# A change to a kernel

A Trainium2 kernel in raw Bass. Each change is traced through the code before it is run; then its result is given, and at the end why.

## The inputs

From the reference program:

~~~python
D_MODEL = 1024
BATCH = 1
SEQ = 256
DEPTH = 1
HEAD_DIM = 64
ATT_WIDTH = D_MODEL // 2
RWKV_WIDTH = D_MODEL - ATT_WIDTH
ATT_HEADS = ATT_WIDTH // HEAD_DIM
RWKV_HEADS = RWKV_WIDTH // HEAD_DIM
MIX_WIDTH = ATT_WIDTH + RWKV_WIDTH
DILATED_PATTERNS = ((128, 1), (512, 4), (2048, 16))
DECAY_LORA = 64
AAA_LORA = 64
GATE_LORA = 128
SHIFT_WIDTH = 3 * RWKV_WIDTH + DECAY_LORA + AAA_LORA + GATE_LORA
IN_WIDTH = 3 * ATT_WIDTH + SHIFT_WIDTH
PEER_N_KEYS = 128
PEER_N_EXPERTS = PEER_N_KEYS * PEER_N_KEYS
PEER_HEADS = 8
PEER_KEY_DIM = 256
PEER_TOPK = 16
PEER_TOKEN_BLOCK = 128
NORM_EPS = 1e-6
LNX_EPS = 64e-5
MASK_VALUE = -1e30
DEPTH_2 = 2
ROPE_THETA = 10000.0
GM_HEADS = D_MODEL // 2 // HEAD_DIM
GM_CHUNK = 128
NSA_HEADS = D_MODEL // 2 // HEAD_DIM
NSA_KV = NSA_HEADS // 4
NSA_HPG = NSA_HEADS // NSA_KV
CMP_LEN = 32
CMP_STRIDE = 16
SEL_BLOCK = 64
SEL_TOPN = 8
WINDOW = 512
Q_BLOCK = 128
POOL_WIDTH = D_MODEL // 2
POOL_WINDOWS = (2, 4, 8, 16)
S5_GROUP_CH = 16
def setup_inputs(seed=0):
    out = dict(first_inputs(seed))
    for name, value in second_inputs(seed + 1).items():
        if name != "x":
            out[name + "_2"] = value
    return out
def setup_inputs(seed=0):
    import zlib
    import numpy as np
    out = dict(_drawn_inputs(seed))
    spreads = {}
    factors = {'norm1_g': 2.911,
     'q_norm_g': 8.0,
     'k_norm_g': 8.0,
     'w_decay_up': 5.082,
     'k_k': 3.239,
     'lnx_g': 5.521,
     'lnx_b': 31.437,
     'norm2_g': 7.29}
    for name, (base, spread) in spreads.items():
        noise = np.random.default_rng([zlib.crc32(name.encode()), seed]).standard_normal(out[name].shape)
        drawn = base * np.exp(spread * noise) if base else spread * noise
        out[name] = __import__('jax').numpy.asarray(drawn.astype(out[name].dtype))
    for name, factor in factors.items():
        out[name] = (out[name] * factor).astype(out[name].dtype)
    return out
~~~

## The kernel

This version passes the check below. Parts that the changes do not touch are left out, as marked.

~~~python
from collections import namedtuple
from contextlib import ExitStack, contextmanager
import numpy as np
import concourse.bass as bass
from concourse import mybir
F32 = mybir.dt.float32
F32R = mybir.dt.float32r
U32 = mybir.dt.uint32
ACT = mybir.ActivationFunctionType
ALU = mybir.AluOpType
AXX = mybir.AxisListType.X
P = 128
S = 256
# ... lines 14 to 16 left out
HD = 64
NH = 8
# ... lines 19 to 21 left out
LINE = 32
# ... lines 23 to 48 left out
HALF = P // 2
LEVELS = (2, 4, 8, 16, 32)
# ... lines 51 to 78 left out
        after = (j > i) if d == 0 else (j < i)
# ... lines 80 to 103 left out
def build(nc, A):
    with ExitStack() as ctx:
        def sb(name, shape, dt=F32, where=ctx):
            return where.enter_context(nc.sbuf_tensor(name, shape, dt))
# ... lines 108 to 123 left out
        ps = ctx.enter_context(nc.psum_tensor("ps", [P, 8, 512], F32))
# ... lines 125 to 131 left out
        sets = [[sem(f"stage{j}_{i}") for i in range(44)] for j in range(2)]
# ... lines 133 to 141 left out
        def stage(clear=()):
            mine, other = sets[stages[0] % 2], sets[1 - stages[0] % 2]
            again = stages[0] > 0
            stages[0] += 1
            with nc.Block() as block:
                if again:
                    @block.gpsimd
                    def _(pool):
                        pool.sem_clear(range(other[0].num, other[0].num + len(other)))
                        if clear:
                            pool.sem_clear(range(clear[0].num, clear[0].num + len(clear)))
                yield block, mine
# ... lines 154 to 175 left out
        def product(out, tile, k, source, start, stop, turns=0, token_major=False, src=None):
# ... lines 177 to 179 left out
            for p, (a, b) in enumerate(((0, 0), (0, 1), (1, 0))):
                left, right = (source[b], w[a]) if token_major else (w[a], source[b])
                last = nc.tensor.matmul(out, left, right, start=(start and p == 0), stop=(stop and p == 2),
                                        skip_group_check=True)
            return last
        def product_both(out, tile, k, source, start, stop):
            n = split_no(tile) % PAIRS
            cols = slice(k * P, (k + 1) * P)
            nc.tensor.matmul(out, wh[:, n, cols], source.rearrange("p a t -> p (a t)"), start=start, stop=stop,
                             skip_group_check=True)
            return nc.tensor.matmul(out[:, 0:S], wl[:, n, cols], source[:, 0, :], start=False, stop=stop,
                                    skip_group_check=True)
        def split_high(act, src, gain, done):
            for k in range(KT):
                nc.scalar.activation(srch[:, k, :], src[:, k, :], ACT.Copy, scale=gain(k) if gain else 1.0
                                     ).then_inc(done, 1)
        def split_low(dve, src, gain, high_part, done):
            for k in range(KT):
                dve.wait_ge(high_part, k + 1)
                nc.vector.scalar_tensor_tensor(srcl[:, k, :], src[:, k, :], gain(k) if gain else 1.0,
                                               srch[:, k, :].bitcast(F32), ALU.mult, ALU.subtract).then_inc(done, 1)
# ... lines 201 to 204 left out
        def mean_square(pe, squared, summed, bank=7):
# ... lines 206 to 209 left out
        def sum_squares(pe, squared, begin, end):
            for k in range(begin, end):
                if squared:
                    pe.wait_ge(squared, k + 1)
                last = nc.tensor.matmul(ps[:, 7, 0:S], mat("ones"), sq[:, k, :], start=(k == 0), stop=(k == KT - 1),
                                        skip_group_check=True)
            return last
        def take_rstd(dve, summed, scaled, root, inverted, bank=7):
# ... lines 218 to 234 left out
        def inc(ins):
            ins.then_inc(table_steps, table_n.one())
# ... lines 237 to 391 left out
        def projection(tmp, names, count, src, evacuate, tok_count=0, tok_evacuate=None, gain=None, copies=False, norm=None,
# ... lines 393 to 407 left out
                def bank(i):
# ... lines 409 to 421 left out
                def scalar(act):
# ... lines 423 to 455 left out
                    begin = tok_count
                    if not tok_count:
                        copy_low(0)
                        begin = 1
# ... lines 460 to 486 left out
                def tensor(pe):
# ... lines 488 to 491 left out
                    for i in range(tok_count):
# ... lines 493 to 495 left out
                        for k in range(KT // 2):
# ... lines 497 to 499 left out
                            for t in range(TT):
                                begins, ends = i % 2 == 0 and k == 0, i % 2 == 1 and k == KT // 2 - 1
# ... lines 502 to 516 left out
                    begin = tok_count
# ... lines 518 to 532 left out
                def vector(dve):
# ... lines 534 to 590 left out
                    begin = tok_count
                    if not tok_count:
                        out(0)
                        begin = 1
# ... lines 595 to 645 left out
        def feed_forward(tmp, names):
# ... lines 647 to 858 left out
            done, squares = counter(), [0]
# ... lines 860 to 961 left out
        def attention(pairs, out, tag, loads=None, given=None):
            NP = len(pairs)
            WIDE = max(sum(u["w"]) for u in pairs)
            ends = [p for p in range(NP) if p == NP - 1 or pairs[p + 1]["j"] != pairs[p]["j"]]
# ... lines 966 to 977 left out
            with ExitStack() as tmp, stage() as (block, (scored, shifted, maxed, exped, probs_ready, turned, turned_back,
# ... lines 979 to 992 left out
                def _(pe):
# ... lines 994 to 1002 left out
                    def turn(p):
                        u = pairs[p]
                        pe.wait_ge(probs_ready, p + 1)
                        for x in range(2):
                            if p:
                                pe.wait_ge(turned_back, 2 * p - 1 + x)
                            for kt, tokens, n, at in blocks(u)[0]:
                                for m, t in enumerate(tokens):
                                    dst = ps[0:n, 4 + x, at + m * P:at + (m + 1) * P]
                                    begin = columns(u, t).start + kt * P
# ... lines 1013 to 1018 left out
                    def mix_in(p):
# ... lines 1020 to 1028 left out
                        for kt, tokens, n, at in blocks(u)[0]:
                            for x in range(2):
                                last = nc.tensor.matmul(ps[x * HD:(x + 1) * HD, 6 + group % 2, tokens[0] * P:S],
# ... lines 1032 to 1034 left out
                                                        skip_group_check=True)
# ... lines 1036 to 1044 left out
                def _(dve):
                    n = counter()
                    def shift(p):
# ... lines 1048 to 1064 left out
                        if small[p]:
                            dve.wait_ge(maxed, 2 * p + 2)
                            each = own.rearrange("p x (t n) -> p x t n", t=TT)
# ... lines 1068 to 1071 left out
                    def weigh(p):
# ... lines 1073 to 1084 left out
                        if u["w"][0] == u["w"][1]:
                            each = own.rearrange("p x (t n) -> p x t n", t=TT)
# ... lines 1087 to 1111 left out
                def _(act):
# ... lines 1113 to 1134 left out
                    def copy_out(group):
                        act.wait_ge(mixed, ends[group] + 1)
# ... lines 1137 to 1145 left out
                    for step in range(NP + 4):
# ... lines 1147 to 1150 left out
                        if step >= 4 and step - 4 in ends:
                            copy_out(ends.index(step - 4))
# ... lines 1153 to 1156 left out
        alpha, beta, kappa, rho = (sb(n, [P, 2, 4, S], where=wkv) for n in ("alpha", "beta", "kappa", "rho"))
# ... lines 1158 to 1162 left out
        def late_slot(i):
            slot = i % LATE_RING
            if i >= ADA_LATE - LATE_MORE:
                return rho[:, i - (ADA_LATE - LATE_MORE)].rearrange("p a t -> p (a t)")
            return (alpha, beta, kappa)[slot // 2][:, slot % 2].rearrange("p a t -> p (a t)")
# ... lines 1168 to 1180 left out
        bias = sb("bias", [P, NH, TT, S], where=attn)
        def load_bias(sp):
            sp.dma_start(mats[:, 1:, :], A["mats"][:, 1:, :]).then_inc(mats_in, 16)
            sp.dma_start(lora, A["lora_up"]).then_inc(lora_in, 16)
            for h in range(NH):
# ... lines 1186 to 1193 left out
        with ExitStack() as tmp, stage() as (block, (squared, summed, scaled, root, inverted, spread, c0_ready, c_ready,
# ... lines 1195 to 1202 left out
            def shifted(i):
                return rho[:, i // 4, i % 4, :] if i < 8 else shift_rest[:, i - 8, :]
            @block.sync
            def _(sp):
                for i in range(LATE_W_IN + LATE_RING, LATE_PREP):
                    late_load(sp, i)
                sp.wait_ge(table_in, 16 * NH)
# ... lines 1210 to 1254 left out
            def _(dve):
# ... lines 1256 to 1282 left out
                for b, name in enumerate(("q_norm_g", "k_norm_g")):
                    cols = slice(1024 * b, 1024 * b + 1024)
# ... lines 1285 to 1307 left out
        v_tok = vtok
# ... lines 1309 to 1315 left out
        ends = sb("ends", [P, 2, 4, 2], where=feat)
        with stage() as (block, (squashed, g_squashed, raised_w, raised_a, sig_w, sig_a, v, omka_ready, sq_ready, summed,
                                 kk_ready, kk_root, kk_inverted, spread, kk_scaled, kd_in, kb_ready, cum_done, exps,
                                 carry_in, late_copied, late_turned, mod_in, gated, g_done, bonus_sum, v_turned, v_copied,
# ... lines 1320 to 1335 left out
            def _(pe):
# ... lines 1337 to 1340 left out
                def decay_bias(d, c):
                    nc.tensor.matmul(ps[:, W_BANK[d] + c, :], mat("ones")[0:1, :],
                                     decay_row[0:1, 2 * d:2 * d + 2, :].rearrange(flat), start=True, stop=False,
                                     skip_group_check=True)
                def decay_product(d, c):
                    nc.tensor.matmul(ps[:, W_BANK[d] + c, :], zT[0:64, 20, c * P:(c + 1) * P], lora[0:64, d, :],
                                     start=False, stop=True, skip_group_check=True).then_inc(raised_w, 1)
# ... lines 1348 to 1353 left out
                def turn_chunk(bank, src, c):
                    for j in range(4):
                        last = nc.tensor.transpose(ps[:, bank, j * P:(j + 1) * P], src[:, j, c * P:(c + 1) * P],
# ... lines 1357 to 1403 left out
                pe.wait_ge(g_done, 1)
# ... lines 1405 to 1418 left out
            def _(act):
# ... lines 1420 to 1437 left out
                for d in range(2):
# ... lines 1439 to 1443 left out
                    nc.scalar.activation(chunks(rho[:, d]), own, ACT.Exp, scale=-sign).then_inc(exps, 1)
                    nc.scalar.activation(chunks(alpha[:, d]), other, ACT.Exp, scale=-sign if d == 0 else DECAY
                                         ).then_inc(exps, 1)
                    nc.scalar.activation(ends[:, d], ps[:, CUM_BANK:CUM_BANK + 4, P - 1:3 * P + 1:2 * P + 1], ACT.Copy
# ... lines 1448 to 1451 left out
                nc.scalar.activation(gT[:, :, :].rearrange(flat), both, ACT.Copy).then_inc(g_done, 1)
                act.wait_ge(carry_in, 2)
                nc.scalar.activation(carry[:, :, :], carry[:, :, :], ACT.Exp, scale=-DECAY)
                for c in range(TT):
                    act.wait_ge(v_turned, c + 1)
                    nc.scalar.activation(v_tok[:, c, :], ps[:, (0, 7)[c], :], ACT.Copy).then_inc(v_copied, 1)
# ... lines 1458 to 1461 left out
            def _(dve):
                n = counter()
                def carry_over(d):
                    dve.wait_ge(ends_in, d + 1)
                    nc.vector.tensor_tensor(carry[:, d, :], ends[:, d, :, 0], ends[:, d, :, 1], ALU.subtract
                                            ).then_inc(carry_in, 1)
                def scaled_by_decay(d):
# ... lines 1469 to 1473 left out
                    nc.vector.tensor_tensor(rho[:, d], rho[:, d], rT, ALU.mult)
                    dve.wait_ge(exps, 3 * d + 3)
                    nc.vector.tensor_tensor(alpha[:, d], alpha[:, d], kk[:, :, :], ALU.mult)
# ... lines 1477 to 1519 left out
        states = [sb(f"state{d}", [P, NH, HD], where=solve) for d in range(2)]
        cross = sb("cross", [P, NH, HALF], where=solve)
        Y, Lm = ([sb(f"{n}{d}", [P, NH, HALF], where=solve) for d in range(2)] for n in ("prod", "lower"))
        def full(tensor, at):
            return tensor[:, at:at + 4, :].rearrange("p a (b t) -> p (a b) t", t=P)
        def halved(tensor, at):
            return tensor[:, at:at + 2, :].rearrange("p a (b t) -> p (a b) t", t=HALF)
        MT, N1 = [full(hT, 0), full(sq, 0)], [full(hT, 4), full(sq, 4)]
        N2 = [full(zT, 0), full(zT, 8)]
        LT, X, XT = [halved(zT, 4), halved(zT, 12)], [halved(zT, 6), halved(zT, 14)], [halved(mix, 4), halved(mix, 6)]
        G, SA = LT, X
        heads = "p h t -> p (h t)"
        def half_mat(name, d, part=slice(0, P)):
            return mats[part, MAT[name], d * HALF:(d + 1) * HALF]
        def every_head(m, n=NH):
            return m.unsqueeze(1).broadcast_to([m.shape[0], n, m.shape[1]])
        def place_of(h):
            return h % 2 * 4 + h // 2
        def rows(h):
            return slice(HD * (h % 2), HD * (h % 2) + HD)
        def half_rows(b):
            return slice(HALF * b, HALF * b + HALF)
# ... lines 1542 to 1548 stand in the diff
                xt_masked = each[38:40]
                Y_BANK, X_BANK, XT_BANK, G_BANK = ((b, 4 + b) for b in range(4))
                LAST = len(LEVELS) - 1
                def bank_heads(d, b, n=HALF):
                    return ps[:, 4 * d + b, 0:NH * HALF].rearrange("p (h t) -> p h t", t=n)
                @block.tensor
                def _(pe):
                    def block(d, bank, to, left, right, of, at):
                        return nc.tensor.matmul(ps[half_rows(to), bank, at * HALF:(at + 1) * HALF],
                                                left[half_rows(of), at, :], right[half_rows(of), at, :], start=True,
                                                stop=True)
                    def lower_product(d):
                        for at in range(NH):
# ... lines 1562 to 1564 left out
                    def inverse_products(d, last_level):
                        for at in range(NH):
                            for b in range(2):
                                if not last_level:
                                    x_last = block(d, X_BANK[d], b, XT[d], Y[d], 1 - b, at)
                                last = block(d, XT_BANK[d], 1 - b, Y[d], XT[d], 1 - b, at)
                            if at == NH - 1 and not last_level:
                                x_last.then_inc(x_done[d], 1)
                        last.then_inc(xt_done[d], 1)
                    def extra(lv, q):
                        left, right = ((kappa, alpha), (beta, rho), (kappa, rho))[lv]
                        turn = 2 * lv + q
                        if turn:
                            for d in range(2):
                                pe.wait_ge(masked[d], turn)
                        for j in range(4):
                            for d in range(2):
                                r = rows(q ^ d)
                                last = nc.tensor.matmul(ps[:, G_BANK[d], j * P:(j + 1) * P], left[r, d, j, cols[d]],
                                                        right[r, d, j, cols[d]], start=True, stop=True)
                        last.then_inc(extra_done, 1)
                    def of_states(bank, left, swapped):
                        for d in range(2):
                            both_heads = states[d][:, :, :].rearrange("p (q j) e -> p j q e", q=2)
                            for j in range(4):
                                for b in range(2) if swapped else (None,):
                                    r = slice(0, P) if b is None else half_rows(1 - b)
                                    tokens = cols[d] if b is None else slice(cols[d].start + b * HALF,
                                                                             cols[d].start + (b + 1) * HALF)
# ... lines 1594 to 1618 stand in the diff
                                                    beta[rows(h), d, h // 2, cols[d]],
                                                    alpha[rows(h), d, h // 2, cols[d]], start=True, stop=True)
                        last.then_inc(lt_done, 1)
                        for j in range(4):
                            for n, (left, right) in enumerate(((alpha, beta), (beta, alpha))):
                                for h in (2 * j, 2 * j + 1):
                                    for b in range(2):
                                        mine = slice(chunk[d] * P + b * HALF, chunk[d] * P + (b + 1) * HALF)
                                        last = nc.tensor.matmul(
                                            ps[half_rows(b ^ n), 4 * d + 2 + h % 2, (4 * n + j) * HALF:(4 * n + j + 1) * HALF],
                                            left[rows(h), d, j, mine], right[rows(h), d, j, mine], start=True, stop=True)
                        last.then_inc(x0_done, 1)
                    for lv in range(len(LEVELS)):
                        for d in range(2):
                            if lv == 0:
                                pe.wait_ge(cross_ready[d], 1)
                            pe.wait_ge(level_in[d], lv + 1)
                            pe.wait_ge(x_ready[d], lv + 1)
                            lower_product(d)
                            if lv == 0 and d == 0:
                                for e in range(2):
                                    pe.wait_ge(x0_masked[e], 2)
                                    pe.wait_ge(xt_masked[e], 1)
                                extra(0, 0)
                        if lv in (1, 2):
                            extra(lv, 0)
# ... lines 1645 to 1658 stand in the diff
                        for d in range(2):
                            r, other = half_rows(d ^ b), half_rows(1 - (d ^ b))
                            if turn == 0:
                                pe.wait_ge(xt_ready[d], len(LEVELS) + 1)
                                pe.wait_ge(early_ready[d], 1)
                            else:
                                pe.wait_ge(late_ready[d], 1)
                            for at in range(NH):
                                last = nc.tensor.matmul(ps[r, Y_BANK[d], at * HALF:(at + 1) * HALF], XT[d][other, at, :],
                                                        G[d][other, at, :], start=True, stop=True)
                            last.then_inc(u_done[d], 1)
                        if turn == 0:
                            for d in range(2):
                                early = half_rows(d)
                                pe.wait_ge(sa_ready[d], 1)
                                for at in range(NH):
                                    last = nc.tensor.matmul(ps[early, G_BANK[d], at * HALF:(at + 1) * HALF],
                                                            cross[early, at, :], SA[d][early, at, :], start=False,
                                                            stop=True, skip_group_check=True)
# ... lines 1678 to 1686 stand in the diff
                                hv = slice(h * HD, (h + 1) * HD)
                                dst = ps[rows(h), XT_BANK[d], h // 2 * HD:(h // 2 + 1) * HD]
                                nc.tensor.matmul(dst, bk_tok[:, d, 0, hv], SA[d][:, place_of(h), :], start=True, stop=False)
                                last = nc.tensor.matmul(dst, bk_tok[:, d, 1, hv], v_tok[:, chunk[d], hv], start=False,
                                                        stop=True)
                            last.then_inc(state_ready[d], 1)
                @block.scalar
                def _(act):
                    for d in range(2):
                        early, late = half_rows(d), half_rows(1 - d)
                        act.wait_ge(lt_done, d + 1)
                        for b in range(2):
                            r = half_rows(b)
# ... lines 1700 to 1705 left out
                    for lv in range(len(LEVELS)):
                        for d in range(2):
                            act.wait_ge(y_done[d], lv + 1)
                            if lv:
                                act.wait_ge(xt_done[d], lv)
                            nc.scalar.activation(Y[d][:, :, :], bank_heads(d, 0), ACT.Copy).then_inc(y_copied[d], 1)
                    for d in range(2):
                        early_at = half_rows(1 - d)
                        act.wait_ge(g_done[d], 1)
# ... lines 1715 to 1717 left out
                    for d in range(2):
                        late_at = half_rows(d)
# ... lines 1720 to 1723 left out
                def _(pool):
# ... lines 1725 to 1730 left out
                    for lv in range(1, len(LEVELS)):
                        for d in range(2):
                            pool.wait_ge(y_done[d], lv)
                            lower(d, LEVELS[lv]).then_inc(level_in[d], 1)
                @block.vector
                def _(dve):
                    def mask_extra(lv, q):
                        dst, mask = ((MT, "strict"), (N1, "upto"), (N2, "upto"))[lv]
                        dve.wait_ge(extra_done, 2 * lv + q + 1)
                        for d in range(2):
                            at = 4 * (q ^ d)
                            nc.vector.tensor_tensor(dst[d][:, at:at + 4, :],
                                                    ps[:, G_BANK[d], :].rearrange("p (h t) -> p h t", t=P),
                                                    every_head(mat(f"{mask}{d}"), 4), ALU.mult).then_inc(masked[d], 1)
                    if first_chunk:
# ... lines 1746 to 1748 left out
                    for d in range(2):
                        dve.wait_ge(x0_done, d + 1)
                        for q in range(2):
                            nc.vector.tensor_tensor(X[d][:, 4 * q:4 * q + 4, :],
                                                    ps[:, 4 * d + 2 + q, 0:4 * HALF].rearrange("p (h t) -> p h t", t=HALF),
# ... lines 1754 to 1758 left out
                        nc.vector.tensor_tensor(XT[d][:, :, :].rearrange("p (q h) t -> p q h t", q=2),
                                                ps[:, 4 * d + 2:4 * d + 4, 4 * HALF:8 * HALF].rearrange(
                                                    "p q (h t) -> p q h t", t=HALF),
                                                half_mat("half_level1", d).unsqueeze(1).unsqueeze(1).broadcast_to(
                                                    [P, 2, 4, HALF]), ALU.mult).then_inc(xt_masked[d], 1)
# ... lines 1764 to 1767 left out
                    for lv in range(len(LEVELS)):
                        if lv < 3:
                            mask_extra(lv, 0)
                        for d in range(2):
                            for matrix, bank, done, ready in ((X, 1, x_done, x_ready), (XT, 2, xt_done, xt_ready)):
                                if matrix is X and lv == LAST:
                                    continue
                                dve.wait_ge(done[d], lv + 1)
                                dve.wait_ge(ready[d], lv + 1)
                                nc.vector.tensor_tensor(matrix[d][:, :, :], matrix[d][:, :, :], bank_heads(d, bank),
                                                        ALU.subtract).then_inc(ready[d], 1)
                        if lv < 3:
                            mask_extra(lv, 1)
                    for turn in range(2):
                        for d in range(2):
                            r = half_rows(d ^ turn)
                            dve.wait_ge(u_done[d], turn + 1)
                            nc.vector.tensor_scalar(SA[d][r, :, :].rearrange(heads), ps[r, Y_BANK[d], :], -1.0, None,
                                                    ALU.mult).then_inc(sa_ready[d], 1)
                    for d in range(2):
                        dve.wait_ge(y_ready[d], 1)
                        mine = ysum[:, chunk[d], :].rearrange("p (j q e) -> p q j e", q=2, e=HD)
                        new = ps[:, X_BANK[d], :].rearrange("p (q j e) -> p q j e", q=2, e=HD)
                        if first_chunk:
# ... lines 1792 to 1794 left out
                    if first_chunk:
# ... lines 1796 to 1803 left out
        with ExitStack() as tmp, stage() as (block, (v, centred, squared, root, normed, turned, root_in, *_)):
# ... lines 1805 to 1860 left out
        best = sb("best", [P, TT, NH, TOPK], where=peer)
        digits = sb("digits", [P, TOPK], where=peer)
        scores = [free[:, :, :].rearrange("p k t -> p (k t)").rearrange("p (s h n) -> p s h n", s=2, h=NH)
# ... lines 1864 to 1866 left out
        HEADS = TT * NH
# ... lines 1868 to 1872 left out
        with ExitStack() as tmp, stage() as (block, (counted, exp_in, exped, gates_done, dotted, gelued, weighed,
# ... lines 1874 to 1900 left out
            sb("beside_srcs2", [P, LINE // 4])
# ... lines 1902 to 1914 left out
            cmp_gate = sb("cmp_gate", [P, TT, NH], where=nsa)
# ... lines 1916 to 1921 left out
            ws = sb("ws", [P, NH, P], where=gates_in)
# ... lines 1923 to 1931 left out
            sb("beside_hid", [P, 3 * LINE // 4], where=tmp_even)
# ... lines 1933 to 1936 left out
            def ahead_of(head):
                return head + 3 if head else NH
# ... lines 1939 to 1975 left out
            def _(pe):
                def query(i):
# ... lines 1978 to 1981 left out
                    def constants():
# ... lines 1983 to 1986 left out
                        for k in range(KT):
                            cols = slice(k * P, (k + 1) * P)
                            nc.tensor.matmul(const_columns(i), wh[:, n, cols], shifts[:, k, :], start=(k == 0),
                                             stop=False, skip_group_check=True)
                            last = nc.tensor.matmul(const_columns(i), wl[:, n, cols], shifts[:, k, :], start=False,
                                                    stop=(k == KT - 1), skip_group_check=True)
# ... lines 1993 to 2036 left out
                def turn(t):
                    pe.wait_ge(query_out, T_QUERY)
                    pe.wait_ge(score_copied, 2 * NH)
# ... lines 2040 to 2044 left out
                for s in range(TT * SLOTS):
# ... lines 2046 to 2049 left out
                    for half in range(2):
                        last = nc.tensor.matmul(y_part(t, half), diag[:, s % DIAGS, :],
                                                row[:, s % ROWS, D + half * 512:D + (half + 1) * 512],
                                                start=(slot == 0), stop=(slot == SLOTS - 1), skip_group_check=True)
# ... lines 2054 to 2065 left out
                    if ahead < NH:
# ... lines 2067 to 2183 left out
            def _(dve):
                n = counter()
                def choose(head, meanwhile):
# ... lines 2187 to 2192 left out
                    def top16(units):
                        for u, (values, out, places) in enumerate(units):
                            settle(u)
                            nc.vector.max(out[:, 0:8], values).then_inc(chosen, n.one())
                        for values, out, places in units:
                            settle(len(units) - 1)
                            nc.vector.max_index(places[:, 0:8], out[:, 0:8], values).then_inc(chosen, n.one())
                        for values, out, places in units:
                            settle(len(units) - 1)
                            nc.vector.match_replace(values, out[:, 0:8], values, -3e38).then_inc(chosen, n.one())
                        for values, out, places in units:
                            settle(len(units) - 1)
                            nc.vector.max(out[:, 8:16], values).then_inc(chosen, n.one())
                        for values, out, places in units:
                            settle(len(units) - 1)
                            nc.vector.max_index(places[:, 8:16], out[:, 8:16], values).then_inc(chosen, n.one())
# ... lines 2209 to 2539 left out
        def double(pool, size, parts, until, first):
# ... lines 2541 to 2543 left out
            each = S5T // parts
            for part in range(parts):
                of = slice(part * each, (part + 1) * each)
# ... lines 2547 to 2626 left out
        def quarter(i):
            return slice(32 * i, 32 * i + 32)
# ... lines 2629 to 2641 left out
        def odd_mixer(tmp, names, came, ffn_written, decay_rows, b_views, work):
# ... lines 2643 to 2679 left out
            def tensor(pe):
# ... lines 2681 to 2693 left out
                def tok(i):
                    pe.wait_ge(tiles_freed, first + FEATURES + i + 1)
                    for k in range(KT // 2):
                        src_k = i % 2 * (KT // 2) + k
                        for t in range(TT):
                            cols = slice(t * P, (t + 1) * P)
# ... lines 2700 to 2709 left out
                def feed(g):
# ... lines 2711 to 2713 left out
                    for c in range(2):
                        for n, (left, odd_step) in enumerate(((s5_b, 1), (s5_bl, 0))):
                            for i in range(4):
                                last = nc.tensor.matmul(ps[:, i, c * PAIRED:(c + 1) * PAIRED], left[quarter(i), g, c, :],
                                                        step_of(g, i, odd_step), start=(n == 0), stop=(n == 1))
                    last.then_inc(fed, 1)
                def read_out(g):
                    terms = ((b1, 0, turned, 2 * g + 1), (b2, 0, turned, 2 * g + 2), (b3, 1, crossed, 2 * g + 1),
                             (b4, 1, crossed, 2 * g + 2))
                    for i in range(4):
                        nc.tensor.matmul(ps[quarter(i), 4 + g, 0:PAIRED], s5_cb[quarter(i), g, :], step_of(g, i, 0),
                                         start=True, stop=False, skip_group_check=True)
                    for n, (b, part, ready, count) in enumerate(terms):
                        pe.wait_ge(ready, count)
                        for i in range(4):
                            nc.tensor.matmul(ps[quarter(i), 4 + g, PAIRED:S], s5_c[:, part, 4 * g + i, :], b[:, i, :],
                                             start=False, stop=(n == 3), skip_group_check=True)
                        for i in range(4):
                            last = nc.tensor.matmul(ps[quarter(i), 4 + g, 1:PAIRED], s5_cl[:, part, 4 * g + i, :],
                                                    b[:, i, 0:PAIRED - 1], start=False, stop=(n == 3),
                                                    skip_group_check=True)
                    last.then_inc(out_ready, 1)
                def pool_of(pair):
                    pe.wait_ge(tok_out, pair + 1)
                    for g in (2 * pair, 2 * pair + 1):
                        chans = slice(g * P, (g + 1) * P)
                        bank = pool_bank(g)
                        nc.tensor.matmul(bank[:, 0:P], ozt[:, 0, chans], band[:, g, 0:P], start=True, stop=True,
                                         skip_group_check=True)
                        nc.tensor.matmul(bank[:, P:S], ozt[:, 1, chans], band[:, g, P:S], start=True, stop=False,
                                         skip_group_check=True)
                        last = nc.tensor.matmul(bank[:, P:P + WIDEST], ozt[:, 0, chans], band[:, g, S:S + WIDEST],
                                                start=False, stop=True, skip_group_check=True)
# ... lines 2747 to 2977 left out
                    tt(b3, zre[:, g % 2], table(wim, g), ALU.mult).then_inc(crossed, 1)
                    tt(b4, zim[:, g % 2], table(wre, g), ALU.mult).then_inc(crossed, 1)
            return Part(sync, scalar, tensor, vector, gpsimd, given, sums_to)
        with ExitStack() as tmp, stage() as (block, names):
            every = iter(names + late)
            def some(n):
                return [next(every) for _ in range(n)]
            def out_names():
                free, high_sem, low_sem, squares, copied, written = some(6)
                return [free, high_sem, low_sem, squares, None, None, None, None, copied, None, None, written, None]
            work = sb("out_low", [P, 2, S], where=tmp), sb("out_whole", [P, 2, S], where=tmp)
# ... lines 2989 to 2994 stand in the diff
                             aside=dict(sync=load_s5, gpsimd=start_tables, vector=lambda dve: None))
            ffn2 = add_layer(gain=norm_w(1, 0), source=srcs2, came=ffn1.given, give=(srcs2, norm_w(1, 1)),
                             aside=dict(sync=lambda sp: None, gpsimd=tables_gpsimd, vector=tables_vector))
            gu, gu_low, hid, *_ = buffers
            more_decay = sb("more_decay", [P, 2, S], where=tmp)
            def by_tiles(tensor):
                return tensor.rearrange("p a t -> p (a t)").rearrange("p (i t) -> p i t", t=PAIRED)
            mixer = odd_mixer(tmp, some(28), ffn2.given, lambda pe: first_banks_written(pe, 2),
                              [by_tiles(part[:, :, :]) for part in (work[1], more_decay)],
                              [by_tiles(part[:, half]) for part in (gu, gu_low) for half in range(2)],
# ... lines 3005 to 3071 left out
def layout(a):
# ... lines 3073 to 3117 left out
    first = (np.arange(P) < HALF).astype(np.float32)[:, None]
# ... lines 3119 to 3144 left out
    slopes = np.exp2(-8.0 * (np.arange(NH, dtype=np.float32) + 1) / NH).astype(np.float32)
# ... lines 3146 to 3177 left out
~~~

## The check

Each version is built for the chip and then run in the instruction-level simulator with its race detector on. The run must end, and the outputs must be finite and agree with the reference within bounds. A version can fail by a data race, a semaphore race, a deadlock, NaN or inf, wrong values, a read of memory that it has not written, or a refusal by the build. The simulator fills memory that was never written with NaN and refuses most reads of bytes that still belong to an earlier tile.

## Change 1, to the kernel above

~~~diff
--- before.py
+++ after.py
@@ -1542,7 +1542,7 @@
         for first_chunk in (True, False):
             chunk = [0, 1] if first_chunk else [1, 0]
             cols = [slice(c * P, c * P + P) for c in chunk]
-            with stage() as (block, (lt_done, x0_done, extra_done, w, *each)):
+            with stage() as (block, (lt_done, x0_done, extra_done, blocks_done, *each)):
                 (lt_ready, cross_ready, level_in, x_ready, xt_ready, y_done, y_copied, x_done, xt_done, masked, g_done,
                  early_ready, u_done, sa_ready, late_done, late_ready, y_ready, state_ready,
                  x0_masked) = (each[2 * i:2 * i + 2] for i in range(19))
@@ -1594,25 +1594,28 @@
                                     nc.tensor.matmul(ps[r, bank[d], :].rearrange("p (q j e) -> p j q e", q=2, e=HD)[:, j],
                                                      left[:, d, j, tokens], both_heads[:, j], start=(j == 0), stop=False,
                                                      skip_group_check=True)
-                    def triangles(bank, matrix, right, begun, swapped, ends):
-                        def put(d, h, of, t, begin):
-                            at = place_of(h)
-                            return nc.tensor.matmul(ps[half_rows(1 - t if swapped else t), bank[d], at * HD:(at + 1) * HD],
-                                                    matrix[d][of, at, t * HALF:(t + 1) * HALF], right(d, h)[of], start=begin,
-                                                    stop=ends, skip_group_check=True)
-                        for h in range(NH):
-                            begin = h == 0 and not begun
-                            put(0, h, slice(0, P), 1, begin)
-                            put(1, h, slice(0, P), 0, begin)
-                            first = put(0, h, half_rows(0), 0, begin)
-                            second = put(1, h, half_rows(1), 1, begin)
-                        return first, second
-                    def values(d, h):
-                        return v_tok[:, chunk[d], h * HD:(h + 1) * HD]
-                    def with_states(bank, left, matrix, swapped):
+                    def block_of_values(bank, matrix, d, h, s, t, swapped, begin):
+                        at = place_of(h)
+                        return nc.tensor.matmul(ps[half_rows(1 - t if swapped else t), bank[d], at * HD:(at + 1) * HD],
+                                                matrix[d][half_rows(s), at, t * HALF:(t + 1) * HALF],
+                                                v_tok[half_rows(s), chunk[d], h * HD:(h + 1) * HD], start=begin, stop=False,
+                                                skip_group_check=True)
+                    def first_blocks(bank, left, matrix, swapped):
                         if not first_chunk:
                             of_states(bank, left, swapped)
-                        return triangles(bank, matrix, values, not first_chunk, swapped, False)
+                        for h in range(NH):
+                            begin = first_chunk and h == 0
+                            last = [block_of_values(bank, matrix, d, h, s, t, swapped, begin)
+                                    for d, s, t in ((1, 1, 0), (0, 0, 0), (0, 1, 1))]
+                        for ins in last:
+                            ins.then_inc(blocks_done, 1)
+                    def second_blocks(bank, matrix, swapped, term):
+                        pe.wait_ge(blocks_done, 3 * term)
+                        for h in range(NH):
+                            block_of_values(bank, matrix, 1, h, 0, 0, swapped, False)
+                            second = block_of_values(bank, matrix, 1, h, 1, 1, swapped, first_chunk and h == 0)
+                            first = block_of_values(bank, matrix, 0, h, 0, 1, swapped, False)
+                        return first, second
                     for d in range(2):
                         for h in range(NH):
                             last = nc.tensor.matmul(ps[:, 4 * d + h % 2, h // 2 * P:h // 2 * P + P],
@@ -1645,14 +1648,18 @@
                         elif lv == 3:
                             for d in range(2):
                                 pe.wait_ge(masked[d], 6)
-                            for last, done in zip(with_states(G_BANK, alpha, MT, True), g_done):
-                                last.then_inc(done, 1)
+                            first_blocks(G_BANK, alpha, MT, True)
                         elif lv == LAST:
-                            with_states(X_BANK, rho, N2, False)
+                            first_blocks(X_BANK, rho, N2, False)
                         for d in range(2):
                             pe.wait_ge(y_copied[d], lv + 1)
                             pe.wait_ge(xt_ready[d], lv + 1)
                             inverse_products(d, lv == LAST)
+                            if d == 0 and lv == 3:
+                                for last, done in zip(second_blocks(G_BANK, MT, True, 1), g_done):
+                                    last.then_inc(done, 1)
+                            if d == 0 and lv == LAST:
+                                second_blocks(X_BANK, N2, False, 2)
                         if lv < 3:
                             extra(lv, 1)
                     for b, turn in ((0, 0), (1, 1)):
@@ -1678,9 +1685,10 @@
                                 last.then_inc(late_done[d], 1)
                     for d in range(2):
                         pe.wait_ge(sa_ready[d], 2)
-                    for last, ready in zip(triangles(X_BANK, N1, lambda d, h: SA[d][:, place_of(h), :], True, False, True),
-                                           y_ready):
-                        last.then_inc(ready, 1)
+                        for at in range(NH):
+                            last = nc.tensor.matmul(ps[:, X_BANK[d], at * HD:(at + 1) * HD], N1[d][:, at, :],
+                                                    SA[d][:, at, :], start=False, stop=True, skip_group_check=True)
+                        last.then_inc(y_ready[d], 1)
                     if first_chunk:
                         for d in range(2):
                             for h in range(NH):
@@ -2989,6 +2997,7 @@
             def into_xT(i, src):
                 return nc.vector.tensor_tensor(one(xT, i), src, one(xT, i), ALU.add)
             out_even = projection(tmp, out_names(), T_OUT, mix, into_xT, came=from_attention, give=(srcs2, norm_w(0, 2)), work=work)
+            sb("beside_hid_odd", [P, 3 * LINE], where=tmp)
             add_layer, buffers, first_banks_written, inverted = feed_forward(tmp, some(16))
             ffn1 = add_layer(gain=norm_w(0, 2), source=srcs2, came=out_even.given, sums_to=out_even.sums_to,
                              give=(srcs2, norm_w(1, 0)),
~~~

### Trace

1. The diff, hunk by hunk.
 - Hunk 1: the stage's fourth semaphore changes name from `w` to `blocks_done`; `each` keeps its position.
 - Hunk 2: `triangles`, `values` and `with_states` go. `block_of_values`, `first_blocks` and `second_blocks` come, touching `ps` through `bank[d]`, `matrix[d]`, `v_tok` and `blocks_done`.
 - Hunk 3: at `lv == 3` the target is `G_BANK` from `MT`; at `LAST` it is `X_BANK` from `N2`. The second half is issued after `inverse_products(0, ...)`, and `g_done` moves there.
 - Hunk 4: the `N1` product becomes one K=128, M=128 matmul per head, with `sa_ready` and `y_ready` handled per direction.
 - Hunk 5: a pad `beside_hid_odd` of [128, 96] fp32, 384 bytes per partition, in `tmp`.

2. Semaphore count. `sets` holds 44 per stage. Four names leave `each` with 40. Nineteen pairs take 0 to 37, and `xt_masked = each[38:40]` takes the last two, so the unpacking is unchanged. The printed lines of this stage use no semaphore `w`. Some lines of the stage are left out and are not guessed at.

3. Bank numbers. `((b, 4 + b) for b in range(4))` gives Y=(0,4), X=(1,5), XT=(2,6), G=(3,7).

4. Does the new set of blocks cover the old product? The old code had, for d=0, all sources to t=1 and source half 0 to t=0. For d=1 it had all sources to t=0 and source half 1 to t=1. Written as (d,s,t) this is (0,0,1), (0,1,1), (0,0,0), (1,0,0), (1,1,0), (1,1,1). `first_blocks` issues (1,1,0), (0,0,0), (0,1,1). `second_blocks` issues (1,0,0), (1,1,1), (0,0,1). All six appear once, for h 0 to 7. `at = place_of(h)` selects both the matrix slot and the output column, and `v_tok` is read at `h * HD`, as before. Source rows are `half_rows(s)` for both operands, so their start partitions agree.

5. Are the start flags right in the first chunk? With `swapped` true, t=0 goes to rows 64-127 and t=1 to rows 0-63. At h=0 (1,1,0) starts bank 7 rows 64-127, (0,0,0) starts bank 3 rows 64-127, and (0,1,1) starts bank 3 rows 0-63. By the Trainium skill's PSUM page, a start clears the bank only on the quadrants written, so the two starts in bank 3 do not disturb each other. In `second_blocks`, (1,0,0) and (0,0,1) carry False and add to written halves. (1,1,1) carries `first_chunk and h == 0` and is the first writer of bank 7 rows 0-63. For h=1 to 7 the bits of new columns are clear, so they are overwritten. Without the swap the same holds with the halves exchanged in banks 1 and 5.

6. And in the second chunk? `of_states` runs first with `start=(j == 0)`, for each half when swapped and over all 128 rows otherwise. Later j columns find clear bits and overwrite; every block then has begin False and accumulates. This closes.

7. Do two row tiles meet in one bank and quadrant? K=64 matmuls from rows 0-63 and 64-127 are different row tiles, and the PSUM page warns of an error when both write one bank and quadrant together. In `first_blocks`, bank 7 t=0 has only s=1, bank 3 t=0 only s=0, and bank 3 t=1 only s=1. In `second_blocks`, bank 7 t=0 has s=0, bank 7 t=1 has s=1, and bank 3 t=1 has s=0. The tile changes between the calls for bank 7 t=0 and bank 3 t=1. `pe.wait_ge(blocks_done, 3 * term)` stands between them. The remaining pairs in one bank go to different quadrants, which the page reports as measured separately from the colliding case.

8. Does the wait count the right instructions? `last` is rebuilt each h and holds the three h=7 matmuls, each incrementing once. Term 1: value 3 before `wait_ge(3)`. Term 2: value 6 before `wait_ge(6)`. The second three are issued only after the first wait has passed, so no other increment can meet it. Earlier heads are covered because matmuls complete in program order by the TensorE page. All increments precede the waits on PE, so no cycle forms.

9. A K=64 block follows the K=128 `of_states` matmuls in chunk two. At `lv == 3` the last `of_states` writes are bank 7, j=3, b=0 to rows 64-127 and b=1 to rows 0-63; (1,1,0) then writes rows 64-127 of bank 7. Is this a row-tile collision? The measured error is for row tiles of one tiling mode. A K=128 matmul occupies every row group, including that of the next one, and the two matmuls retire in order. The Trainium skill does not state the mixed case further, so a small doubt stays.

10. Is the destination free at `lv == 3`? `pe.wait_ge(masked[d], 6)` means all six `mask_extra` reads of `G_BANK` are over and MT, N1 and N2 are complete. At `LAST`, `x_ready[d] >= 5` was waited before `lower_product` for both d. That is the initial 1 plus the four subtractions of lv 0 to 3, so DVE's last read of banks 1 and 5 is over. At LAST, `inverse_products` skips `X_BANK`, so issuing it between the two calls does not touch X. At lv 3 it writes banks 1 and 2 only.

11. `g_done`. `second_blocks` returns `first, second`: (0,0,1) of h=7 for `g_done[0]`, (1,1,1) of h=7 for `g_done[1]`. All other writers of each bank in `first_blocks` and `second_blocks` precede these on PE. The scalar engine waits on `g_done` only after its five rounds of Y copies, and PE needs no G copy before `early_ready`, so the later increment blocks nothing. G aliases LT; those Y copies require `y_done[d] >= 5`, after the last `lower_product`, so LT is free then.

12. The N1 product. The old call had begun True, swapped False, ends True, so its output was `half_rows(t)`; the new one writes `ps[:, X_BANK[d]]` directly with the same orientation. It also includes the formerly skipped block (s=1,t=0 for d=0; s=0,t=1 for d=1). Are those bytes written and zero? `mask_extra(1, q)` writes all 128 partitions and all P columns of four heads, for q=0 and 1, multiplied by the `upto` mask of that direction. The dropped block is the side the mask zeroes, so it adds zero. SA has both halves by `sa_ready[d] >= 2`.

13. `y_ready[0]` now fires while PE works on d=1. DVE then reads bank 1 while PE writes bank 5: different banks. State products read both SA tensors and come after both waits. Accumulation with start=False lands on bits set by the LAST blocks.

14. The pad adds 384 bytes per partition and has a name not seen elsewhere in the printed code. Nothing reads it. The `tmp` total cannot be formed because most allocations are left out, so a shortage of space cannot be excluded.

15. Weighing. No fault follows from the printed lines. The riskiest new access is the `second_blocks` write to bank 7 t=0 and bank 3 t=1 from the other row tile; `pe.wait_ge(blocks_done, 3 * term)` closes it. Remaining doubts are the mixed K=128 to K=64 succession and the unseen space total. The forecast is a pass.

Verdict before the run: it passes the check (chance of passing: 86 in 100).

### Result

The version passed the check. It also gave the right result on a Trainium2 chip.

## Why change 1 passed

A near version failed with a data race:

~~~text
PsumBankConflict: PSUM bank conflict (core 0): PE WRITE(ps) and the earlier DVE READ(ps) both use PSUM bank 5, partitions 0-31, and nothing orders them: the earlier instruction is DVE instruction #228 and engine PE is only synchronized with DVE instructions through #226.
Prior Instruction I-2762 : DVE TensorTensor wait:S[stage1_11]>=4 out=[dt.float32@zT_set+3584:[[5632, 128], [1, 512]]] in=[dt.float32@zT_set+3584:[[5632, 128], [1, 512]], dt.float32@ps_set+2560:[[4096, 128], [1, 512]]] op=AluOpType.subtract  update:S[stage1_11]++1
[cut]
~~~

From that version to this one:

~~~diff
--- before.py
+++ after.py
@@ -1639,10 +1639,4 @@
                             pe.wait_ge(x_ready[d], lv + 1)
                             lower_product(d)
-                            if lv == 3 and d == 0:
-                                for e in range(2):
-                                    pe.wait_ge(masked[e], 6)
-                                first_blocks(G_BANK, alpha, MT, True)
-                            if lv == LAST and d == 0:
-                                first_blocks(X_BANK, rho, N2, False)
                             if lv == 0 and d == 0:
                                 for e in range(2):
@@ -1653,12 +1647,18 @@
                             extra(lv, 0)
                         elif lv == 3:
-                            for last, done in zip(second_blocks(G_BANK, MT, True, 1), g_done):
-                                last.then_inc(done, 1)
+                            for d in range(2):
+                                pe.wait_ge(masked[d], 6)
+                            first_blocks(G_BANK, alpha, MT, True)
                         elif lv == LAST:
-                            second_blocks(X_BANK, N2, False, 2)
+                            first_blocks(X_BANK, rho, N2, False)
                         for d in range(2):
                             pe.wait_ge(y_copied[d], lv + 1)
                             pe.wait_ge(xt_ready[d], lv + 1)
                             inverse_products(d, lv == LAST)
+                            if d == 0 and lv == 3:
+                                for last, done in zip(second_blocks(G_BANK, MT, True, 1), g_done):
+                                    last.then_inc(done, 1)
+                            if d == 0 and lv == LAST:
+                                second_blocks(X_BANK, N2, False, 2)
                         if lv < 3:
                             extra(lv, 1)
~~~

The easiest place to break is `first_blocks(X_BANK, rho, N2, False)`. It writes banks 1 and 5 as soon as PE reaches it, while DVE still subtracts those banks from `X`. DVE's last read of bank 5 before that write is the `lv == 3` subtraction for d=1: it waits for `x_ready[1]` at 4 and raises it to 5. At `LAST`, the line that keeps the write behind it is `pe.wait_ge(x_ready[d], lv + 1)` for d=1, which asks for 5. In this version both trips of that loop finish before `first_blocks`.

The near version called `first_blocks` inside the loop, in the d=0 trip after `lower_product(d)`, when only `x_ready[0]` had been waited for at 5. Its message fits exactly. `stage1_11` is `x_ready[1]`, since four names precede `each` and `x_ready` is the fourth pair. The DVE subtraction waits for 4 and reads `ps_set+2560`, which is 5 × 512, bank 5. DVE's order is X[0], XT[0], X[1], so #226 is likely X[0] and #228 is X[1]. The PE instruction is not printed; it is likely one of the first bank-5 writes of that call.

The rule, that two engines need an order on one bank and quadrant, is in the message and the Trainium skill's PSUM page. This version also ran correctly on the chip; the near version on a chip is not run.

The trace in hindsight. Step 10 decided it: it counts `x_ready[d]` to 5 for both directions and concludes that DVE's last read of banks 1 and 5 is over. The last step nevertheless ranked the row-tile change above that access; the near run shows the `X_BANK` order was the one close to failing. The last sentence of step 7 claims too much: the PSUM page's clean runs on different quadrants of one bank are for two different engines, and for two row tiles of TensorE it quotes AWS that they may not access one bank at the same time. This version passed and ran correctly on the chip with such pairs, which states no general rule. Step 11 (where `y_done` is raised), step 12 (what the `upto` mask zeroes) and step 14 (the `tmp` total) rested on left-out lines. The result settles that the pad fits and that the outputs agree. The K=128 to K=64 succession of step 9 gave the right result on the chip in this version, which states no general rule.

To carry over. When PE writes for both directions are moved into or out of a per-direction loop, count for every bank written, the other direction's too, the wait that covers the last DVE read of it.
